# A change to a kernel

A Trainium2 kernel in raw Bass. Each change is traced through the code before it is run; then its result is given, and at the end why.

## The inputs

From the reference program:

~~~python
D_MODEL = 1024
BATCH = 1
SEQ = 256
DEPTH = 2
NORM_EPS = 1e-6
GLA_HEADS = 4
GLA_DV = D_MODEL // 8
GLA_DK = GLA_DV // 2
GLA_LOWRANK = 16
GLA_TAU = 16.0
GLA_CHUNK = 64
NSA_HEADS = 8
NSA_KV_GROUPS = 2
NSA_HEAD_DIM = D_MODEL // 16
CMP_BLOCK = 32
CMP_STRIDE = 16
CMP_HIDDEN = 4 * NSA_HEAD_DIM
SEL_BLOCK = 64
N_SELECT = 8
WINDOW = 512
Q_BLOCK = 128
D_INNER = 2 * D_MODEL
SSM_HEAD_DIM = 64
SSM_HEADS = D_INNER // SSM_HEAD_DIM
SSM_GROUPS = 4
SSM_STATE = 128
CONV_K = 4
SSM_CHUNK = 64
CONV_CH = D_INNER + 2 * SSM_GROUPS * SSM_STATE
FFN_DENSE = ((8 * D_MODEL // 3 + 127) // 128) * 128
N_EXPERTS = 8
TOP_K = 2
FFN_EXPERT = 7 * D_MODEL // 2
N_EVEN = (DEPTH + 1) // 2
N_ODD = DEPTH // 2
HYB_SPLITS = (GLA_HEADS * GLA_DK, GLA_HEADS * GLA_DK, GLA_HEADS * GLA_DV, GLA_LOWRANK, GLA_HEADS * GLA_DV,
              NSA_HEADS * NSA_HEAD_DIM, 6 * NSA_KV_GROUPS * NSA_HEAD_DIM, 3 * NSA_HEADS)
HYB_IN = sum(HYB_SPLITS)
SSM_SPLITS = (D_INNER, CONV_CH, SSM_HEADS)
def setup_inputs(seed=0):
    out = dict(first_inputs(seed))
    for name, value in second_inputs(seed + 1).items():
        if name != "x":
            out[name + "_2"] = value
    return out
def setup_inputs(seed=0):
    import zlib
    import numpy as np
    out = dict(_drawn_inputs(seed))
    spreads = {}
    factors = {'gla_gk_bias': 5.545,
     'nsa_cmp_pe': 5.256,
     'dense_mod_b': 2.887,
     'ssm_conv_b': 4.995,
     'ssm_d': 3.194,
     'moe_mod_b': 2.681,
     'gdn_norm_g_2': 8.0,
     'ffn_conv_b_2': 8.0}
    for name, (base, spread) in spreads.items():
        noise = np.random.default_rng([zlib.crc32(name.encode()), seed]).standard_normal(out[name].shape)
        drawn = base * np.exp(spread * noise) if base else spread * noise
        out[name] = __import__('jax').numpy.asarray(drawn.astype(out[name].dtype))
    for name, factor in factors.items():
        out[name] = (out[name] * factor).astype(out[name].dtype)
    return out
~~~

## The kernel

This version passes the check below. Parts that the changes do not touch are left out, as marked.

~~~python
import numpy as np
import concourse.bass as bass
from concourse import mybir
from concourse.alu_op_type import AluOpType as ALU
from contextlib import ExitStack, contextmanager
F32 = mybir.dt.float32
R32 = mybir.dt.float32r
AF = mybir.ActivationFunctionType
AX = mybir.AxisListType
D = 1024
T = 256
KC = 8
# ... lines 13 to 74 left out
    def __init__(self, book, sem, name, by=1):
        self.book, self.sem, self.name, self.by, self.n = book, sem, name, by, 0
    def up(self, event=None):
        self.n += self.by
        if event is not None:
            self.book.value[self.name, event] = self.n
        return self.sem, self.by
    def mark(self, event):
        self.book.value[self.name, event] = self.n
    def at(self, event):
        if self.book.counting:
            return self.sem, self.book.value.get((self.name, event), 1)
        return self.sem, self.book.value[self.name, event]
    def now(self):
        return self.sem, self.n
class Done:
    def then_inc(self, *sem):
        return self
DONE = Done()
NOTHING = (None, 0)
class Engine:
    def __init__(self, e):
        self.e, self.passed = e, {}
    def wait_ge(self, sem, n):
        if n > self.passed.get(sem, 0):
            self.passed[sem] = n
            if self.e:
                self.e.wait_ge(sem, n)
    def matmul(self, o, lhsT, rhs, start=True, stop=True, skip=False):
        return self.e.matmul(o, lhsT, rhs, start=start, stop=stop, skip_group_check=skip) if self.e else DONE
    def transpose(self, o, i, ident):
        n = i.shape[0]
        return self.e.transpose(o, i, ident[0:n, 0:n]) if self.e else DONE
    def activation(self, o, i, f, **kw):
        return self.e.activation(o, i, f, **kw) if self.e else DONE
    def table(self):
        return self.e.preload_act_table_set("natural_log_exp_and_others") if self.e else DONE
    def tensor_tensor(self, o, a, b, op):
        return self.e.tensor_tensor(o, a, b, op) if self.e else DONE
    def tensor_scalar(self, o, a, s1, op0, s2=None, op1=None):
        if not self.e:
            return DONE
# ... lines 117 to 122 stand in the diff
        return self.e.tensor_reduce(o, i, AX.X, op, negate=negate) if self.e else DONE
    def reciprocal(self, o, i):
        return self.e.reciprocal(o, i) if self.e else DONE
    def scan(self, o, a, b):
        return self.e.tensor_tensor_scan(o, a, b, 0.0, ALU.mult, ALU.add) if self.e else DONE
    def bn_stats(self, o, i):
        return self.e.bn_stats(o, i) if self.e else DONE
    def bn_aggr(self, o, i):
        return self.e.bn_aggr(o, i) if self.e else DONE
    def memset(self, o, v):
        return self.e.memset(o, v) if self.e else DONE
    def dma_start(self, o, i):
        return self.e.dma_start(o, i) if self.e else DONE
    def scatter_rows(self, o, rows, i):
        return self.e.indirect_dma_start(o, bass.IndirectOffsetOnAxis(ap=rows, axis=0), i, None) if self.e else DONE
    def gather_rows(self, o, i, rows):
        return self.e.indirect_dma_start(o, None, i, bass.IndirectOffsetOnAxis(ap=rows, axis=0)) if self.e else DONE
    def sem_inc(self, sem, n):
        return self.e.sem_inc(sem, n) if self.e else DONE
# ... lines 142 to 157 left out
    def __init__(self, i, t, was, signal=None, landed=NOTHING):
        self.i, self.t, self.was, self.landing, self.landed = i, t, was, signal, landed
# ... lines 160 to 164 left out
        self.now = [None] * len(self.tensors)
        self.next = 0
    def take(self, key, i=None):
        if i is None:
            i, self.next = self.next, (self.next + 1) % len(self.tensors)
        was = self.book.left.get((self.name, self.now[i]), NOTHING)
        assert self.book.counting or self.now[i] is None or was is not NOTHING, (self.now[i], key)
        self.now[i] = key
        self.book.place[self.name, key] = i
        return Place(i, self.tensors[i], was, self.landings[i] if self.landings else None)
    def of(self, key):
        i = self.book.place.get((self.name, key), 0) if self.book.counting else self.book.place[self.name, key]
        landed = self.landings[i].at(key) if self.landings else NOTHING
        return Place(i, self.tensors[i], NOTHING, None, landed)
    def leave(self, key, signal):
        self.book.left[self.name, key] = signal.now()
# ... lines 181 to 186 left out
    def take(self, key):
        i = self.numbers[self.k % len(self.numbers)]
        self.k += 1
        return self.ring.take(key, i)
# ... lines 191 to 209 left out
    def __init__(self, key, of, ks, cs, last, home=None, apart=0):
        self.apart = apart
        self.key, self.of, self.ks, self.cs, self.last, self.home = key, of, ks, cs, last, home
# ... lines 213 to 221 left out
def row_units(key, width, c0, per, last=True):
# ... lines 223 to 235 left out
class Units:
    def __init__(self, S, name, units, size, stack=None, slots=None, buffers=None, depth=NUNIT):
# ... lines 238 to 240 left out
        self.S, self.name, self.units = S, name, list(units)
# ... lines 242 to 260 left out
    def split_hi(self, e, n):
        u, S = self.units[n], self.S
# ... lines 263 to 266 left out
        e.activation(self.view(self.hi, n), u.raw(s.t), AF.Copy).then_inc(*S.a.up((self.name, "hi", n)))
    def low_signal(self, n):
        return self.S.g if n in self.on_gpsimd else self.S.v
    def split_lo(self, e, n):
        u, S = self.units[n], self.S
# ... lines 272 to 281 left out
    def columns(self, e, n, hT, hTl, o, c0=0, w=128, ready=None, idle=0):
        hi, lo = self.parts(e, n)
        idle_products(self.S.c, e, o[:, 0:128], idle)
        for k in range(KC):
            if ready:
                e.wait_ge(*ready(k))
# ... lines 288 to 303 left out
        self.gen, self.pace, self.calls, self.count, self.done = gen(self), (1, 1), 0, 0, set()
# ... lines 305 to 319 left out
class Kit:
    def __init__(self, nc, io, cn, out):
        self.nc, self.io, self.cn, self.out = nc, io, cn, out
# ... lines 323 to 326 left out
        psum = [self.ctx.enter_context(nc.psum_tensor(f"ps{i}", [128, 512], F32)) for i in range(8)]
        self.psum = self.ring("psum", psum)
        self.banks = self.pool(range(8))
        slots = self.sb("slots", [128, NSLOT, SLOT])
        self.slot = [slots[:, i, :] for i in range(NSLOT)]
        self.slots = self.ring("slots", self.slot, "weights")
        self.K = {}
# ... lines 334 to 336 left out
    def sb(self, name, shape, stack=None, dt=F32):
        return (self.ctx if stack is None else stack).enter_context(self.nc.sbuf_tensor(name, list(shape), dt))
# ... lines 339 to 344 left out
    def put(self, at, name, shape, dt=F32):
        with self.above(at) as stack:
            return self.sb(name, shape, stack, dt)
    def event_signal(self, name, by=1):
        s = Signal(self.book, self.ctx.enter_context(self.nc.semaphore(name)), name, by)
        self.signals.append(s)
        return s
# ... lines 352 to 360 left out
        self.K[name] = self.sb("k_" + (as_ or name), [128, self.cn[name].shape[1]], stack)
# ... lines 362 to 371 left out
    def load(self, e, key, src, of, pieces=None, slots=None):
# ... lines 373 to 386 left out
def norm_scalar(c, e, S, ready):
    e.wait_ge(*c.first.g.at("eps"))
    e.table()
    for h in range(2):
        e.wait_ge(*ready[h])
        e.activation(c.xn[:, h, :], c.X[:, h, :], AF.Square, accum_out=c.ssq[:, h:h + 1]).then_inc(*S.a.up())
        e.wait_ge(*S.a.now())
        e.activation(c.rst[:, h:h + 1], c.ssq[:, h:h + 1], AF.Ln, scale=1.0 / D, bias=c.eps[:, :]).then_inc(*S.a.up())
# ... lines 395 to 402 left out
def turn_tensor(c, e, S, src, ready, idle=(0, 0)):
    e.wait_ge(*c.ident_landed.at("ident"))
    for n in range(4):
        h, k0 = n // 2, n % 2 * 4
        ps = c.banks.take((S.name, "turned", n))
# ... lines 408 to 410 left out
        e.wait_ge(*ready[n * len(ready) // 4])
# ... lines 412 to 423 left out
def modulated_vector(c, e, S, name, hT, hTl, h):
    s1, s2 = c.s12[name]
    e.wait_ge(*columns_ready(c, name))
    e.wait_ge(*S.t.at(("turned", 2 * h)))
    for j in (4 * h, 4 * h + 1):
        n, i0, k, hs, x = modulated_piece(c, j)
        ps = c.psum.of((S.name, "turned", n))
        for i in range(2):
            e.tensor_scalar(x[:, i, :], ps.t[:, (i0 + i) * 128:(i0 + i + 1) * 128], s1[:, k + i:k + i + 1], ALU.mult, s2[:, k + i:k + i + 1], ALU.add).then_inc(*S.v.up(("modulated", j)))
# ... lines 433 to 438 left out
def modulated_scalar(c, e, S, name, hT, h, own_first=False):
    s1, s2 = c.s12[name]
    e.wait_ge(*columns_ready(c, name))
    def high(j):
        n, i0, k, hs, x = modulated_piece(c, j)
        e.wait_ge(*(S.v if n % 2 == 0 else S.a).at(("modulated", j)))
        e.activation(hT[:, k:k + 2, hs], x, AF.Copy).then_inc(*S.a.up(("HT", j)))
    for j in (4 * h + 2, 4 * h + 3):
# ... lines 447 to 449 left out
        ps = c.psum.of((S.name, "turned", n))
        e.wait_ge(*S.t.at(("turned", n)))
        for i in range(2):
            e.activation(x[:, i, :], ps.t[:, (i0 + i) * 128:(i0 + i + 1) * 128], AF.Identity, scale=s1[:, k + i:k + i + 1], bias=s2[:, k + i:k + i + 1]).then_inc(*S.a.up(("modulated", j)))
# ... lines 454 to 456 left out
def turned_scalar(c, e, S, hT):
    for n in range(4):
        h, k0 = n // 2, n % 2 * 4
        ps = c.psum.of((S.name, "turned", n))
        e.wait_ge(*S.t.at(("turned", n)))
        e.activation(hT[:, k0:k0 + 4, h * 128:(h + 1) * 128], ps.t[:, :].rearrange("p (a t) -> p a t", t=128), AF.Copy).then_inc(*S.a.up(("HT", n)))
# ... lines 463 to 466 left out
        ps = c.psum.of((S.name, "turned", n))
# ... lines 468 to 470 left out
def project_tensor(c, e, S, U, hi, lo, first, tiles, ready, banks=None, begin=None, after=None):
    count = len(tiles)
    o = {}
    def one(n, h):
        u_hi, u_lo = U.parts(e, first + n)
        hs = slice(h * 128, (h + 1) * 128)
        for f, g in enumerate(tiles[n]):
# ... lines 478 to 481 left out
            e.wait_ge(*ready(g))
            for i in range(2):
                cs = slice(i * 512, (i + 1) * 512)
# ... lines 485 to 488 left out
            for i in range(2):
                cs = slice(i * 512, (i + 1) * 512)
# ... lines 491 to 516 left out
def project_quarters(c, e, S, U, hi, lo, first, tiles, ready, banks=None, begin=None, after=None, hold=2):
    count = len(tiles)
    o = {}
    def one(n, h, i):
        u_hi, u_lo = U.parts(e, first + n)
        hs, cs = slice(h * 128, (h + 1) * 128), slice(i * 512, (i + 1) * 512)
        for f, g in enumerate(tiles[n]):
            start, end = n == 0 and f == 0, n == count - 1 and g == tiles[n][-1]
            e.wait_ge(*ready(g))
# ... lines 526 to 561 left out
def gated_vector(c, e, S, U, name, then):
    g = c.gates[GATE_SLOT[name]]
    c.side_v.until((name, "rows"))
    e.wait_ge(*c.side.v.at(("gate", name)))
    e.wait_ge(*S.t.at(("turned", 3)))
    for h in range(2):
        for i in range(2):
            cs = slice(i * 512, (i + 1) * 512)
# ... lines 570 to 573 left out
            e.tensor_tensor(c.xn[:, h, cs], ps.t[:, :], g[:, cs], ALU.mult).then_inc(*S.v.up())
            c.psum.leave((S.name, U.name, "sum", h, i), S.v)
            e.wait_ge(*S.v.now())
            e.tensor_tensor(c.X[:, h, cs], c.X[:, h, cs], c.xn[:, h, cs], ALU.add).then_inc(*S.v.up(("X", h)))
    S.v.mark("gated")
def first(c):
    io, K, X, xn = c.io, c.K, c.X, c.xn
    S = c.first = Stage(c, "first")
    for n in ("causal", "tie", "iota", "before", "ident"):
        c.const(n)
    ones = c.ones = c.sb("ones", [128, 128])
    parts = {
# ... lines 586 to 590 left out
        "m": [(n + "_mod_b", r128(io[n + "_mod_b"][0])) for n in ("hyb", "dense", "ssm", "moe")],
# ... lines 592 to 597 left out
                          (f"fconvb{l}", r128(io["ffn_conv_b_2"][l]))]
    parts["ln"] = [(f"ln{i}_{n}{l}", r128(io[f"ln{i}_{n}_2"][l])) for l in range(2) for i in (1, 2) for n in ("g", "b")]
    vec = c.vec = {}
    cols, count = {}, {}
    for block, ps in parts.items():
        count[block] = sum(s.shape[0] for _, s in ps)
        cols[block] = c.sb("v_" + block, [128, count[block]])
        at = 0
        for name, s in ps:
# ... lines 607 to 613 stand in the diff
    for i, n in enumerate(("hyb", "dense", "ssm", "moe")):
        s12[n] = [c.put(12 + i / 16 + j / 32, f"s{j + 1}_{n}", [128, KC]) for j in range(2)]
# ... lines 616 to 636 stand in the diff
        c.load(e, ("hyb_mod", 0), src(0, 0, 4), (4, D))
        c.load(e, ("hyb_mod", 1), src(0, 4, 4), (4, D))
        e.dma_start(X[:, :, :], io["x"][0].rearrange("(h p) d -> p h d", p=128)).then_inc(*x_landed.up("x"))
        c.load(e, ("hyb_mod", 2), src(1, 0, 4), (4, D))
        for (k, n), sig in zip(LATE, p3_landed):
            e.dma_start(p3[:, k:k + n, :], src(1, 4 + k, n)).then_inc(*sig.up("p3"))
        for n in ("causal", "tie", "iota", "before"):
            e.dma_start(K[n][:, :], c.cn[n]).then_inc(*const_landed.up("consts"))
    def rows_of(e, b):
        at = 0
        for _, s in parts[b]:
            e.dma_start(rows[b][at:at + s.shape[0], :], s).then_inc(*rows_landed[b].up("rows"))
            at += s.shape[0]
    def scalar(e):
        rows_of(e, "c")
# ... lines 652 to 658 stand in the diff
        n = count[b]
        e.wait_ge(*ps.was)
        e.wait_ge(*ident_landed.at("ident"))
        e.wait_ge(*rows_landed[b].at("rows"))
        e.transpose(ps.t[:, 0:n], rows[b][0:n, :], K["ident"]).then_inc(*S.t.up(("cols", b)))
    def turned(e, b):
        ps = c.psum.of(("cols", b))
# ... lines 666 to 698 stand in the diff
        e.tensor_scalar(sc_e[:, :], sc_e[:, :], 1.0, ALU.add).then_inc(*S.v.up())
        e.wait_ge(*S.v.now())
# ... lines 701 to 715 stand in the diff
                    x = p3[:, k - 4, :]
                else:
                    piece = ("hyb_mod", 2 * part + k // 4)
# ... lines 719 to 739 stand in the diff
    def jobs():
        for name, slot, third, which in SIDE:
# ... lines 742 to 748 stand in the diff
                free[2] = c.hyb.v.at("gated")
# ... lines 750 to 756 stand in the diff
            yield
            for n, (part, k) in enumerate(chunks):
                if n + 2 < len(chunks):
                    get(n + 2)
                yield
# ... lines 762 to 810 stand in the diff
            yield
            yield
            for n, (part, k) in enumerate(chunks):
# ... lines 814 to 832 stand in the diff
    c.side_gpsimd, c.side_vector, c.side_tensor = side_gpsimd, side_vector, side_tensor
    S.sync, S.tensor, S.vector, S.scalar, S.gpsimd = sync, tensor, vector, scalar, gpsimd
    return S
def hybrid(c):
    io, K, X, xn, vec, ones = c.io, c.K, c.X, c.xn, c.vec, c.ones
    F = c.first
    S = c.hyb = Stage(c, "hyb")
    v, a, t, g = S.v, S.a, S.t, S.g
    W = io["hyb_w_in"][0]
# ... lines 842 to 863 left out
    be, dec = c.sb("be", [128, 2, 4], ph), c.sb("dec", [128, 2, 4], ph)
# ... lines 865 to 895 left out
    Sc = c.sb("cs", [128, 2, 8, 16], pg)
# ... lines 897 to 923 left out
    def gpsimd(e):
# ... lines 925 to 928 left out
        e.dma_start(onr[:, :], io["gla_out_norm"][0].partition_broadcast(128)).then_inc(*gla_landed.up("consts"))
# ... lines 930 to 940 left out
    def tile_tensor(e, n):
# ... lines 942 to 956 left out
        ps = bk1.take(("hyb_tile", n))
# ... lines 958 to 960 left out
        if C <= n < KV0:
# ... lines 962 to 965 left out
            e.transpose(ps.t[0:64, 0:32], pe_sb[:, j, :], K["ident"]).then_inc(*t.up(("pe", j)))
    def tile_scalar(e, n):
# ... lines 968 to 977 left out
        ps = c.psum.of(("hyb_tile", n))
        x = ps.t[:, 0:256]
        if QK <= n < QK + 2:
            e.wait_ge(*t.at(("tile", n)))
            e.activation(q2[:, n - QK, :], x, AF.Copy, scale=0.125).then_inc(*a.up(("q2", n - QK)))
        elif Q <= n < C:
            e.wait_ge(*t.at(("tile", n)))
            e.activation(qT[:, n - Q, :], x, AF.Copy, scale=0.125).then_inc(*a.up(("qT", n - Q)))
        elif n in (KV0, KV1):
            j = 0 if n == KV0 else 1
            e.wait_ge(*t.at(("tile", n)))
            e.activation(kb[j][:, :], x, AF.Copy).then_inc(*a.up(("kb", j)))
        elif n in (KV0 + 1, KV1 + 1):
# ... lines 991 to 994 left out
            e.activation(vT[j][:, :], x, AF.Copy).then_inc(*a.up(("vT", j)))
# ... lines 996 to 1003 left out
        ps = None if R <= n < QK or V <= n < Q else c.psum.of(("hyb_tile", n))
# ... lines 1005 to 1085 left out
    def gla_scalar(e, n):
        if n == Z:
            e.table()
        elif n == GATES:
# ... lines 1090 to 1094 left out
            e.activation(za[:, :, :], za[:, :, :], AF.Ln, bias=1.0).then_inc(*a.up("softplus"))
# ... lines 1096 to 1100 left out
        elif GATES + 2 <= n < GATES + 4:
            for f in (n - GATES - 2,):
                for i in range(4):
                    e.activation(Ee[:, f, i * 64:(i + 1) * 64], cum[:, f, i * 64:(i + 1) * 64], AF.Exp, scale=-1.0 / 16, bias=be[:, f, i:i + 1]).then_inc(*a.up("Ee"))
    def norm_heads_scalar(e):
        sq, og8 = AT[:, :, :, :].rearrange("p g a v -> p (g a) v"), Og[:, :, :, :].rearrange("p h a v -> p (h a) v")
        e.wait_ge(*v.at(("Og", 1, 1)))
        for i in range(8):
            e.activation(sq[:, i, :], og8[:, i, :], AF.Square, accum_out=vs[:, i:i + 1]).then_inc(*a.up())
        e.wait_ge(*a.now())
        e.activation(vs[:, :], vs[:, :], AF.Ln, scale=1.0 / 128, bias=c.eps[:, :]).then_inc(*a.up())
        e.wait_ge(*a.now())
        e.activation(vs[:, :], vs[:, :], AF.Exp, scale=-0.5).then_inc(*a.up("gla_rst"))
    def scale_heads_scalar(e):
        og8 = Og[:, :, :, :].rearrange("p h a v -> p (h a) v")
        e.wait_ge(*a.at("gla_rst"))
        for i in range(8):
            e.activation(og8[:, i, :], og8[:, i, :], AF.Copy, scale=vs[:, i:i + 1]).then_inc(*a.up("Ogn"))
# ... lines 1119 to 1122 left out
    def gla_vector(e, n):
        if n == Z:
# ... lines 1125 to 1127 left out
            for f in range(2):
                e.tensor_scalar(zb[:, f, :], ps.t[:, f * 256:(f + 1) * 256], vec["gk_bias"][:, f:f + 1], ALU.add).then_inc(*v.up("zb"))
# ... lines 1130 to 1139 left out
            e.tensor_scalar(be[:, :, :], cum[:, :, :].rearrange("p f (n c) -> p f n c", c=64)[:, :, :, 63], 1.0 / 16, ALU.mult).then_inc(*v.up("be"))
# ... lines 1141 to 1182 left out
        ps = bk1.take(("hyb_vb", j))
# ... lines 1184 to 1189 left out
        ps = c.psum.of(("hyb_vb", j))
# ... lines 1191 to 1194 left out
        ps = bk1.take("hyb_gt")
# ... lines 1196 to 1201 left out
        ps = c.psum.of("hyb_gt")
# ... lines 1203 to 1219 left out
        ps = bk2.take(("nsa_hx", j))
# ... lines 1221 to 1227 left out
    def hidden_scalar(e, j):
        ps = c.psum.of(("nsa_hx", j))
        e.wait_ge(*t.at(("hx", j)))
        e.wait_ge(*v.at("zb"))
        e.activation(hx[:, j, :], ps.t[0:30, 0:256], AF.Copy).then_inc(*a.up(("hx", j)))
        c.psum.leave(("nsa_hx", j), a)
    def turn_hidden_tensor(e):
        ps = bk2.take("nsa_hid")
# ... lines 1236 to 1242 left out
        ps = c.psum.of("nsa_hid")
# ... lines 1244 to 1270 left out
        ps = bk2.take("nsa_kcT")
# ... lines 1272 to 1278 left out
        ps = bk2.take("nsa_vct")
# ... lines 1280 to 1285 left out
        ps = c.psum.of("nsa_kcT")
# ... lines 1287 to 1289 left out
        ps = c.psum.of("nsa_vct")
# ... lines 1291 to 1294 left out
        ps = [bk2.take(("nsa_Sc", gi)) for gi in range(2)]
# ... lines 1296 to 1339 left out
        ps = bk2.take("nsa_pc")
# ... lines 1341 to 1345 left out
    def turn_compressed_scalar(e):
        ps = c.psum.of("nsa_pc")
        e.wait_ge(*t.at("pc"))
        for hf in range(2):
            e.activation(PTc[hf][:, :], ps.t[:, hf * 128:(hf + 1) * 128], AF.Copy).then_inc(*a.up(("PTc", hf)))
# ... lines 1351 to 1406 left out
        ps = bkb[br].take(("nsa_p", br, hf, hd))
# ... lines 1408 to 1415 left out
        ps = c.psum.of(("nsa_p", br, hf, hd))
# ... lines 1417 to 1422 left out
        ps = bkb[br].take(("nsa_o", br, hf))
# ... lines 1424 to 1440 left out
        ps = c.psum.of(("nsa_o", br, hf))
# ... lines 1442 to 1594 left out
        c.side_banks = bs
# ... lines 1596 to 1603 left out
        project_quarters(c, e, S, O, mh, ml, 0, [[k] for k in range(8)], lambda k: v.at(("ml", k)), [[5, 6], [7, 2]], None, out_after)
        c.side_banks = c.banks
# ... lines 1606 to 1670 left out
    S.sync, S.tensor, S.vector, S.scalar, S.gpsimd = sync, tensor, vector, scalar, gpsimd
# ... lines 1672 to 1693 left out
def dense(c):
    io, X, xn = c.io, c.X, c.xn
    before = c.hyb
    S = c.dense = Stage(c, "dense")
# ... lines 1698 to 1800 left out
    S.early_vector, S.units, S.down = early_vector, U, NU
    S.sync, S.tensor, S.vector, S.scalar, S.gpsimd = sync, tensor, vector, scalar, gpsimd
    return S
def mamba(c):
    io, K, X, xn, vec, ones, gates = c.io, c.K, c.X, c.xn, c.vec, c.ones, c.gates
    before = c.dense
    S = c.mamba = Stage(c, "ssm")
    v, a, t, g = S.v, S.a, S.t, S.g
    W = io["ssm_w_in"][0]
# ... lines 1810 to 1879 left out
    bx, by, bt, bst = c.pool(range(0, 5)), c.pool([5]), c.pool([6]), c.pool([7])
# ... lines 1881 to 1923 left out
        ps = bx.take(("ssm", n))
# ... lines 1925 to 1943 left out
        ps = c.psum.of(("ssm", n))
# ... lines 1945 to 1957 left out
        ps = c.psum.of(("ssm", n))
# ... lines 1959 to 2049 left out
            e.tensor_copy(cmc[:, :, :].rearrange("p a b -> p (a b)"), ps.t[:, 64:128]).then_inc(*v.up("cols"))
# ... lines 2051 to 2118 left out
        project_tensor(c, e, S, U, yh, yl, OUT, [[k] for k in range(16)], lambda k: v.at(("yl", k // 4)), [[0, 1], [2, 3]],
                       None, lambda e, n: parts(part_tensor, e, OUT + n))
# ... lines 2121 to 2165 left out
    S.early_vector, S.units = early_vector, U
    S.sync, S.tensor, S.vector, S.scalar, S.gpsimd = sync, tensor, vector, scalar, gpsimd
    return S
def experts(c):
    io, K, X, xn, ones, gates = c.io, c.K, c.X, c.xn, c.ones, c.gates
    before = c.mamba
# ... lines 2172 to 2186 left out
    to, fro = c.sb("eto", [128, 4], ph, mybir.dt.int32), c.sb("efro", [128, 4], ph, mybir.dt.int32)
# ... lines 2188 to 2201 left out
    s1, s2 = c.s12["moe"]
# ... lines 2203 to 2221 left out
    def at(n):
        return n // PER, n % PER
# ... lines 2224 to 2237 left out
        return S is again or x in (0, NE - 1)
# ... lines 2239 to 2298 left out
        ps = ubanks.take((S.name, "hT", x, j))
# ... lines 2300 to 2305 left out
        ps = c.psum.of((S.name, "hT", x, j))
# ... lines 2307 to 2313 left out
        ps = c.psum.of((S.name, "hT", x, j))
# ... lines 2315 to 2317 left out
    def put_tensor(e, S, x):
        for hf in range(2):
            for i in range(2):
# ... lines 2321 to 2324 left out
                cs = slice(i * 512, (i + 1) * 512)
# ... lines 2326 to 2342 left out
    def use_tensor(e, S, W, n):
# ... lines 2344 to 2364 left out
        for f in range(2):
            r = 2 * d + f
            e.wait_ge(*S.v.at(("hTl", x, r // 4)))
            for i in range(2):
                cs = slice(i * 512, (i + 1) * 512)
# ... lines 2370 to 2373 left out
            for i in range(2):
                cs = slice(i * 512, (i + 1) * 512)
# ... lines 2376 to 2401 left out
    def rounded_sum_scalar(e, S, x):
        for i in range(2):
            cs = slice(i * 512, (i + 1) * 512)
            e.wait_ge(*S.v.at(("Y", x, i)))
            e.activation(Yh[:, cs], Y[:, cs], AF.Copy).then_inc(*S.a.up(("Yh", x, i)))
    def low_sum_vector(e, S, x):
        for i in range(2):
            cs = slice(i * 512, (i + 1) * 512)
# ... lines 2410 to 2488 left out
        ps = c.banks.take("moe_logits")
# ... lines 2490 to 2497 left out
        ps = c.banks.take("moe_pos")
# ... lines 2499 to 2513 left out
        ps = c.psum.of("moe_logits")
# ... lines 2515 to 2536 left out
        ps = c.psum.of("moe_pos")
# ... lines 2538 to 2560 left out
        e.tensor_copy(to[:, :], rowf[:, :]).then_inc(*v.up("to"))
# ... lines 2562 to 2571 left out
        e.tensor_tensor(gt[:, :, :], gt[:, :, :], bc(e1_[:, :], 2, 8), ALU.mult).then_inc(*v.up("gate"))
# ... lines 2573 to 2685 left out
def layer(c, l):
    io, K, X, xn, ones, vec = c.io, c.K, c.X, c.xn, c.ones, c.vec
    before = c.again if l == 0 else c.layer0
    S, F = Stage(c, f"layer{l}"), Stage(c, f"layer{l}_ffn")
# ... lines 2690 to 2700 left out
    def at(kb, name, shape, dt=F32):
        return c.put(B + kb, f"{name}{l}", shape, dt)
# ... lines 2703 to 2816 left out
    columns_landed, tables_landed, rows_landed, S.rows2_landed = [c.event_signal(f"{n}{l}_landed", 16) for n in ("columns", "tables", "norm1_rows", "norm2_rows")]
# ... lines 2818 to 3056 left out
    def part_scalar(e, what, *i):
# ... lines 3058 to 3111 left out
        if what == "p" and i[1] % 4:
# ... lines 3113 to 3117 left out
            e.activation(PT[:, hd:hd + 2, 0:hf + 1, :], ps.t[:, 0:256 * (hf + 1)].rearrange("p (a k q) -> p a k q", a=2, q=128), AF.Copy).then_inc(*a.up(("PT", hf)))
# ... lines 3119 to 3141 left out
    def part_vector(e, what, *i):
# ... lines 3143 to 3236 left out
        if what == "px":
            for h in range(2):
                hs = slice(h * 4, h * 4 + 4)
                name, x, done = ("XP", Xi, "X0") if i < 6 else ("PX", Xt, "Xt")
                ps = c.psum.of(key((name, i, h)))
                e.wait_ge(*(v.at((done, i - 1, h)) if i < 6 else a.at((done, i - 1, h))))
                e.wait_ge(*t.at((name, i, h)))
                e.tensor_tensor(flat(x[:, hs, :]), flat(x[:, hs, :]), ps.t[:, :], ALU.subtract).then_inc(*v.up((done, i, h)))
# ... lines 3245 to 3267 left out
        if what == "normed":
            hs = slice(4 * i, 4 * i + 4)
            e.wait_ge(*(v.at("og") if i else a.at("o0")))
            e.wait_ge(*t.at("o1" if i else "s1"))
# ... lines 3272 to 3352 left out
    def mix_scalar(e, ks):
        for k in ks:
            ps = c.psum.of(key("mT", k))
            e.wait_ge(*t.at(("mT", k)))
            e.activation(mh[:, k, :], ps.t[:, 0:256], AF.Copy).then_inc(*a.up(("mh", k)))
# ... lines 3358 to 3363 left out
    def post_scalar(e, which):
        e.table()
        for h in range(2):
            e.wait_ge(*v.at((which, "mv", h)))
            e.activation(rs_[:, h:h + 1], mv[:, h, 1:2], AF.Ln, bias=ln_eps[:, :]).then_inc(*a.up())
            e.wait_ge(*a.now())
            e.activation(rs_[:, h:h + 1], rs_[:, h:h + 1], AF.Exp, scale=-0.5).then_inc(*a.up((which, "rst", h)))
    def quarter_vector(e, units, h, i):
        cs = slice(i * 512, (i + 1) * 512)
        ps = c.psum.of(key(units.name, "sum", h, i))
        e.wait_ge(*t.at((units.name, "sum", h, i)))
        e.scalar_tensor_tensor(xn[:, h, cs], X[:, h, cs], ALPHA, ps.t[:, :], ALU.mult, ALU.add).then_inc(*v.up())
        c.psum.leave(key(units.name, "sum", h, i), v)
        e.wait_ge(*v.now())
        e.bn_stats(st[:, h, i, :], xn[:, h, cs]).then_inc(*v.up())
# ... lines 3379 to 3404 left out
    def post_vector(e, which, units, landed, h):
        for i in range(2):
            cs = slice(i * 512, (i + 1) * 512)
            ps = c.psum.of(key(units.name, "sum", h, i))
            e.wait_ge(*t.at((units.name, "sum", h, i)))
            e.scalar_tensor_tensor(xn[:, h, cs], X[:, h, cs], ALPHA, ps.t[:, :], ALU.mult, ALU.add).then_inc(*v.up())
            c.psum.leave(key(units.name, "sum", h, i), v)
            e.wait_ge(*v.now())
            e.bn_stats(st[:, h, i, :], xn[:, h, cs]).then_inc(*v.up())
# ... lines 3414 to 3417 left out
        for i in range(2):
            cs = slice(i * 512, (i + 1) * 512)
            e.scalar_tensor_tensor(xn[:, h, cs], xn[:, h, cs], mv[:, h, 0:1], lnr[:, 0, cs], ALU.subtract, ALU.mult).then_inc(*v.up())
            e.wait_ge(*v.now())
            e.wait_ge(*a.at((which, "rst", h)))
            e.scalar_tensor_tensor(X[:, h, cs], xn[:, h, cs], rs_[:, h:h + 1], lnr[:, 1, cs], ALU.mult, ALU.add).then_inc(*v.up((which, h, i)))
        v.mark((which, h))
    def hidden_split_scalar(e, i):
        e.wait_ge(*g.at(("h", i)))
        e.activation(fTh[:, i, :], cg[i % 3][:, :], AF.Copy).then_inc(*a.up(("fTh", i)))
# ... lines 3428 to 3435 left out
    def tensor(e):
# ... lines 3437 to 3444 left out
        for n in range(NF):
            for f in range(2):
                ps = c.banks.take(key("ffn", n, f))
                e.wait_ge(*ps.was)
                FU.columns(e, n, hF, hFl, ps.t[:, 0:256], f * 128, ready=lambda k: F.v.at(("HT", 4 + k // 2)), idle=0 if n or f else 6).then_inc(*t.up(("ffn_tile", n, f)))
# ... lines 3450 to 3480 left out
    def scalar(e):
# ... lines 3482 to 3507 left out
        for n in range(FFN_EARLY, len(FU) + AHEAD):
# ... lines 3509 to 3511 left out
            if 0 <= m < NF and m % 2:
                for f in range(2):
                    i = m - 1 + f
                    for what, x, k, r in (("cg", cg, m - 1, i), ("cu", cu, m, 22 + i)):
# ... lines 3516 to 3519 left out
                        e.activation(x[i % 3][:, :], ps.t[:, 0:256], AF.Identity, scale=w2_[:, r:r + 1], bias=wb[:, r:r + 1]).then_inc(*a.up((what, i)))
# ... lines 3521 to 3592 left out
def program(nc, io, cn, out):
# ... lines 3594 to 3596 left out
    last = stages[-1].result
    def sync(e):
        for s in stages:
            s.sync(e)
        for h in range(2):
            e.wait_ge(*last.v.at((last.x_event, h)))
# ... lines 3603 to 3634 left out
        def _(e):
            scalar(Engine(e))
        @block.gpsimd
        def _(e):
            gpsimd(Engine(e))
NAMES = ['x', 'c', 'hyb_norm', 'hyb_mod_w', 'hyb_mod_b', 'hyb_w_in', 'gla_gk_up', 'gla_gk_bias', 'gla_out_norm', 'nsa_cmp_pe',
         'nsa_cmp_w1', 'nsa_cmp_w2', 'hyb_w_out', 'dense_norm', 'dense_mod_w', 'dense_mod_b', 'dense_w_gu', 'dense_w_down',
         'ssm_norm', 'ssm_mod_w', 'ssm_mod_b', 'ssm_w_in', 'ssm_conv_w', 'ssm_conv_b', 'ssm_dt_bias', 'ssm_a_log', 'ssm_d',
         'ssm_gate_norm', 'ssm_w_out', 'moe_norm', 'moe_mod_w', 'moe_mod_b', 'moe_router', 'moe_w_gu', 'moe_w_down', 'final_norm',
# ... lines 3644 to 3650 stand in the diff
    return np.ascontiguousarray(a)
def kernel(**inputs):
    import concourse.bacc as bacc
    from concourse.bass_utils import run_bass_kernel_spmd
    nc = bacc.Bacc("TRN2", target_bir_lowering=False, num_devices=1)
    arrays, io, cn = {}, {}, {}
    for n in NAMES:
        a = laid_out(n, np.asarray(inputs[n]))
        arrays["in_" + n] = a
        io[n] = nc.dram_tensor("in_" + n, a.shape, mybir.dt.float32, kind="ExternalInput").ap()
# ... lines 3661 to 3663 left out
    out = nc.dram_tensor("out", (1, T, D), mybir.dt.float32, kind="ExternalOutput").ap()
# ... lines 3665 to 3667 left out
~~~

## The check

Each version is built for the chip and then run in the instruction-level simulator with its race detector on. The run must end, and the outputs must be finite and agree with the reference within bounds. A version can fail by a data race, a semaphore race, a deadlock, NaN or inf, wrong values, a read of memory that it has not written, or a refusal by the build. The simulator fills memory that was never written with NaN and refuses most reads of bytes that still belong to an earlier tile.

## Change 1, to the kernel above

~~~diff
--- before.py
+++ after.py
@@ -117,6 +117,8 @@
         return self.e.tensor_scalar(o, a, s1, None, op0) if op1 is None else self.e.tensor_scalar(o, a, s1, s2, op0, op1)
     def scalar_tensor_tensor(self, o, a, s, b, op0, op1):
         return self.e.scalar_tensor_tensor(o, a, s, b, op0, op1) if self.e else DONE
+    def product_sum(self, o, a, b, total):
+        return self.e.scalar_tensor_tensor(o, a, 1.0, b, ALU.mult, ALU.mult, accum_out=total) if self.e else DONE
     def tensor_copy(self, o, i):
         return self.e.tensor_copy(o, i) if self.e else DONE
     def tensor_reduce(self, o, i, op, negate=False):
@@ -607,7 +609,7 @@
             vec[name] = cols[block][:, at:at + s.shape[0]]
             at += s.shape[0]
     now, later = ("c", "a", "m"), ("b", "g0", "f0", "h0", "g1", "f1", "h1", "ln")
-    sc, sc_e = c.sb("sc", [128, KC]), c.sb("sc_e", [128, KC])
+    sc, sc_e, gcol = c.sb("sc", [128, KC]), c.sb("sc_e", [128, KC]), c.sb("gcol", [128, KC])
     c.ssq, c.rst, c.eps = c.sb("ssq", [128, 2]), c.sb("rst", [128, 2]), c.sb("eps", [128, 1])
     gates = c.gates = [c.put(4 * i, f"gate{i}", [128, D]) for i in range(3)]
     s12 = c.s12 = {}
@@ -616,21 +618,19 @@
     for l in range(2):
         for i in (1, 2):
             s12[f"ln{i}{l}"] = [vec[f"ln{i}_{n}{l}"] for n in ("g", "b")]
-    macc = c.put(12.5, "macc", [128, D])
+    scrow = c.put(12.5, "scrow", [128, D])
     beside = c.put(16.5, "beside", [128, 2, D])
     p3 = c.put(66.5, "p3", [128, 4, D])
     rows = {b: beside[:, 0, i * 128:(i + 1) * 128] for i, b in enumerate(now)}
     rows.update({b: gates[0][:, i * 128:(i + 1) * 128] for i, b in enumerate(later)})
-    accs = [gates[1], gates[2]]
     ident_landed, x_landed = c.event_signal("ident_landed", 16), c.event_signal("x_landed", 16)
     const_landed, p3_landed = c.event_signal("const_landed", 16), [c.event_signal(f"p3{i}_landed", 16) for i in range(3)]
     rows_landed = {b: c.event_signal(f"rows_{b}_landed", 16) for b in parts}
     c.ident_landed, c.x_landed, c.const_landed = ident_landed, x_landed, const_landed
     side = c.side = Stage(c, "side")
     beside_landed = [c.event_signal(f"beside{i}_landed", 16) for i in range(3)]
-    bias_landed = {n: c.event_signal(f"gate_{n}_landed", 16) for n in s12}
     W = io["hyb_mod_w"][0]
-    src = lambda part, k, n: W[k * 128:(k + n) * 128, part * D:(part + 1) * D].rearrange("(a p) n -> p a n", p=128)
+    src = lambda part, k, n: W[part, k * 128:(k + n) * 128, :].rearrange("(a p) n -> p a n", p=128)
     LATE = ((0, 2), (2, 1), (3, 1))
     def sync(e):
         e.dma_start(K["ident"][:, :], c.cn["ident"]).then_inc(*ident_landed.up("ident"))
@@ -652,7 +652,13 @@
         e.table()
         e.wait_ge(*S.v.at(("cols", "c")))
         e.activation(sc_e[:, :], vec["c"], AF.Exp, scale=-1.0).then_inc(*S.a.up("exp"))
-        for b in now[1:] + later:
+        rows_of(e, "a")
+        for i in range(2):
+            ps = c.psum.of(("scrow", i))
+            e.wait_ge(*S.t.at(("scrow", i)))
+            e.activation(scrow[:, i * 512:(i + 1) * 512], ps.t[:, :], AF.Copy).then_inc(*S.a.up("scrow"))
+            c.psum.leave(("scrow", i), S.a)
+        for b in now[2:] + later:
             rows_of(e, b)
     def turn(e, b, pool):
         ps = pool.take(("cols", b))
@@ -666,33 +672,31 @@
         e.wait_ge(*S.t.at(("cols", b)))
         e.tensor_copy(cols[b][:, :], ps.t[:, 0:count[b]]).then_inc(*S.v.up(("cols", b)))
         c.psum.leave(("cols", b), S.v)
-    def column_sums(e, sig, acc, ready, name, part, pool, ready4=NOTHING):
-        ps = pool.take(("mod", name, part))
-        e.wait_ge(*ps.was)
-        e.wait_ge(*S.g.at("ones"))
-        e.wait_ge(*ready)
-        for i in range(8):
-            if i == 4:
-                e.wait_ge(*ready4)
-            m = e.matmul(ps.t[:, i:i + 1], acc[:, i * 128:(i + 1) * 128], ones[:, 0:1])
-        m.then_inc(*sig.up(("mod", name, part)))
-    def column_done(e, tsig, vsig, name, part):
+    def spread(e, sig, name, ready, cols, pool):
+        for i in range(2):
+            ps = pool.take((*name, i))
+            e.wait_ge(*ps.was)
+            e.wait_ge(*ident_landed.at("ident"))
+            e.wait_ge(*ready)
+            for b in range(4):
+                k = 4 * i + b
+                m = e.matmul(ps.t[:, b * 128:(b + 1) * 128], cols[:, k:k + 1].to_broadcast([128, 128]), K["ident"][:, :])
+            m.then_inc(*sig.up((*name, i)))
+    def column_done(e, sig, name, part):
         s1, s2 = s12[name]
-        ps = c.psum.of(("mod", name, part))
-        e.wait_ge(*tsig.at(("mod", name, part)))
+        s_ = s1 if part else s2
+        e.wait_ge(*sig.now())
         e.wait_ge(*S.v.at(("cols", "m")))
-        s_ = s1 if part else s2
-        e.tensor_tensor(s_[:, :], ps.t[:, 0:8], vec[name + "_mod_b"][:, part * 8:part * 8 + 8], ALU.add).then_inc(*vsig.up(("mod", name, part)))
-        c.psum.leave(("mod", name, part), vsig)
+        e.tensor_tensor(s_[:, :], s_[:, :], vec[name + "_mod_b"][:, part * 8:part * 8 + 8], ALU.add).then_inc(*sig.up(("mod", name, part)))
         if part:
-            e.wait_ge(*vsig.now())
-            e.scalar_tensor_tensor(s1[:, :], s1[:, :], 1.0, vec[name + "_norm"], ALU.add, ALU.mult).then_inc(*vsig.up(("mod", name, "cols")))
+            e.wait_ge(*sig.now())
+            e.scalar_tensor_tensor(s1[:, :], s1[:, :], 1.0, vec[name + "_norm"], ALU.add, ALU.mult).then_inc(*sig.up(("mod", name, "cols")))
     def tensor(e):
-        for b in now:
+        turn(e, "c", c.banks)
+        spread(e, S.t, ("scrow",), S.v.at("sc"), sc, c.banks)
+        for b in now[1:]:
             turn(e, b, c.banks)
-        column_sums(e, S.t, accs[0], S.v.at(("acc", 0)), "hyb", 0, c.banks)
         turn_tensor(c, e, c.hyb, xn, [c.hyb.v.at(("xn", h)) for h in range(2)], (10, 0))
-        column_sums(e, S.t, accs[1], S.v.at(("acc", 1, 0)), "hyb", 1, c.banks, S.v.at(("acc", 1)))
     def vector(e):
         turned(e, "c")
         e.wait_ge(*S.a.at("exp"))
@@ -701,15 +705,14 @@
         e.reciprocal(sc_e[:, :], sc_e[:, :]).then_inc(*S.v.up())
         e.wait_ge(*S.v.now())
         e.tensor_tensor(sc[:, :], sc_e[:, :], vec["c"], ALU.mult).then_inc(*S.v.up("sc"))
-        e.wait_ge(*S.v.now())
+        e.wait_ge(*S.a.at("scrow"))
         for part in range(2):
-            held = NOTHING
             for k in range(8):
                 if part and k >= 4:
                     if k == 4:
                         for b in now[1:]:
                             turned(e, b)
-                        column_done(e, S.t, S.v, "hyb", 0)
+                        column_done(e, S.v, "hyb", 0)
                         for h in range(2):
                             norm_vector(c, e, c.hyb, h)
                     e.wait_ge(*p3_landed[max(0, k - 5)].at("p3"))
@@ -719,21 +722,11 @@
                     s = c.slots.of(piece)
                     e.wait_ge(*s.landed)
                     x = s.t[:, k % 4 * D:(k % 4 + 1) * D]
-                acc = accs[part][:, :]
-                e.wait_ge(*held)
-                if k == 0:
-                    e.tensor_scalar(acc, x, sc[:, 0:1], ALU.mult).then_inc(*S.v.up(("acc", part)))
-                elif part and k == 7:
-                    for i in range(2):
-                        cs = slice(i * 512, (i + 1) * 512)
-                        e.scalar_tensor_tensor(acc[:, cs], x[:, cs], sc[:, k:k + 1], acc[:, cs], ALU.mult, ALU.add).then_inc(*S.v.up(("acc", 1) if i else ("acc", 1, 0)))
-                else:
-                    e.scalar_tensor_tensor(acc, x, sc[:, k:k + 1], acc, ALU.mult, ALU.add).then_inc(*S.v.up(("acc", part)))
-                held = S.v.now()
+                e.product_sum(x, x, scrow[:, :], s12["hyb"][1 - part][:, k:k + 1]).then_inc(*S.v.up())
                 if k % 4 == 3 and not (part and k == 7):
                     c.slots.leave(piece, S.v)
         S.v.mark("early")
-        column_done(e, S.t, S.v, "hyb", 1)
+        column_done(e, S.v, "hyb", 1)
     def gpsimd(e):
         e.memset(ones[:, :], 1.0).then_inc(*S.g.up("ones"))
         e.memset(c.eps[:, :], EPS).then_inc(*S.g.up("eps"))
@@ -742,7 +735,7 @@
             chunks = [(p, k) for p in which for k in range(KC)]
             yield name, slot, [beside[:, 0, :], beside[:, 1, :], gates[third][:, :]], chunks
     def side_gpsimd(e, me):
-        free = [S.t.at(("cols", now[-1])), NOTHING, S.t.at(("mod", "hyb", 1))]
+        free = [S.t.at(("cols", now[-1])), NOTHING, NOTHING]
         for name, slot, bufs, chunks in jobs():
             w = io[name + "_mod_w"][0]
             if name == "moe":
@@ -750,7 +743,7 @@
             def get(n):
                 part, k = chunks[n]
                 e.wait_ge(*free[n % 3])
-                e.dma_start(bufs[n % 3], w[k * 128:(k + 1) * 128, part * D:(part + 1) * D]).then_inc(*beside_landed[n % 3].up((name, n)))
+                e.dma_start(bufs[n % 3], w[part, k * 128:(k + 1) * 128, :]).then_inc(*beside_landed[n % 3].up((name, n)))
             get(0)
             yield
             get(1)
@@ -762,49 +755,40 @@
                 free[n % 3] = side.v.at((name, n))
                 if k == KC - 1:
                     if part == 2:
-                        e.wait_ge(*free[2])
-                        if name == "hyb":
-                            e.wait_ge(*S.t.at(("cols", later[-1])))
-                        if name == "dense":
-                            e.wait_ge(*S.t.at(("mod", "hyb", 0)))
-                        e.dma_start(gates[slot][:, :], io[name + "_mod_b"][0, 2 * D:3 * D].partition_broadcast(128)).then_inc(*bias_landed[name].up("bias"))
                         yield
-                    yield
-                    yield
+                        yield
                     me.done.add((name, "rows" if part == 2 else ("cols", part)))
     def side_vector(e, me):
-        last = NOTHING
+        spread_before = NOTHING
         for name, slot, bufs, chunks in jobs():
+            s1, s2 = s12[name]
             yield
             yield
             for n, (part, k) in enumerate(chunks):
                 yield
+                e.wait_ge(*S.a.at("scrow"))
                 e.wait_ge(*beside_landed[n % 3].at((name, n)))
-                if k == 0:
-                    e.wait_ge(*last)
-                    e.tensor_scalar(macc[:, :], bufs[n % 3], sc[:, 0:1], ALU.mult).then_inc(*side.v.up((name, n)))
-                else:
-                    e.wait_ge(*side.v.at((name, n - 1)))
-                    e.scalar_tensor_tensor(macc[:, :], bufs[n % 3], sc[:, k:k + 1], macc[:, :], ALU.mult, ALU.add).then_inc(*side.v.up((name, n)))
+                if part == 2:
+                    e.wait_ge(*spread_before)
+                e.product_sum(bufs[n % 3], bufs[n % 3], scrow[:, :], (s2, s1, gcol)[part][:, k:k + 1]).then_inc(*side.v.up((name, n)))
                 if k < KC - 1:
                     continue
-                if part == 2:
-                    yield
+                if part < 2:
+                    column_done(e, side.v, name, part)
+                    me.done.add((name, ("cols", part)))
+                    continue
+                e.wait_ge(*side.v.now())
+                e.tensor_tensor(gcol[:, :], gcol[:, :], vec[name + "_mod_b"][:, 16:24], ALU.add).then_inc(*side.v.up(("gcol", name)))
                 yield
                 yield
-                if part < 2:
-                    column_done(e, side.t, side.v, name, part)
-                    last = side.t.at(("mod", name, part))
-                    me.done.add((name, ("cols", part)))
-                    continue
+                if name == "hyb":
+                    e.wait_ge(*S.t.at(("cols", later[-1])))
                 for i in range(2):
                     ps = c.psum.of(("gate", name, i))
-                    g = gates[slot][:, i * 512:(i + 1) * 512]
                     e.wait_ge(*side.t.at(("gate", name, i)))
-                    e.wait_ge(*bias_landed[name].at("bias"))
-                    e.tensor_tensor(g, g, ps.t[:, :], ALU.add).then_inc(*side.v.up(("gate", name)))
+                    e.tensor_copy(gates[slot][:, i * 512:(i + 1) * 512], ps.t[:, :]).then_inc(*side.v.up(("gate", name)))
                     c.psum.leave(("gate", name, i), side.v)
-                last = side.t.at(("gate", name, 1))
+                spread_before = side.t.at(("gate", name, 1))
                 me.done.add((name, "rows"))
     def side_tensor(e, me):
         for name, slot, bufs, chunks in jobs():
@@ -814,19 +798,12 @@
                 yield
                 if k < KC - 1:
                     continue
-                if part == 2:
-                    yield
+                if part < 2:
+                    me.done.add((name, ("cols", part)))
+                    continue
                 yield
                 yield
-                if part < 2:
-                    column_sums(e, side.t, macc, side.v.at((name, n)), name, part, c.side_banks)
-                    me.done.add((name, ("cols", part)))
-                    continue
-                for i in range(2):
-                    ps = c.side_banks.take(("gate", name, i))
-                    e.wait_ge(*ps.was)
-                    e.wait_ge(*side.v.at((name, n)))
-                    e.matmul(ps.t[:, :], ones[:, :], macc[:, i * 512:(i + 1) * 512]).then_inc(*side.t.up(("gate", name, i)))
+                spread(e, side.t, ("gate", name), side.v.at(("gcol", name)), gcol, c.side_banks)
                 me.done.add((name, "rows"))
     c.vectors_tensor = lambda e, i, pool: turn(e, later[i], pool)
     c.vectors_vector = lambda e, i: turned(e, later[i])
@@ -3644,7 +3621,9 @@
          'w_in_2', 'gdn_conv_w_2', 'gdn_a_log_2', 'gdn_dt_bias_2', 'gdn_norm_g_2', 'w_out_2', 'ln1_g_2', 'ln1_b_2', 'w_up_2',
          'ffn_conv_w_2', 'ffn_conv_b_2', 'w_down_2', 'ln2_g_2', 'ln2_b_2']
 def laid_out(name, a):
-    if name == "moe_w_gu":
+    if name in ("hyb_mod_w", "dense_mod_w", "ssm_mod_w", "moe_mod_w"):
+        a = a.reshape(1, D, 3, D).transpose(0, 2, 3, 1)
+    elif name == "moe_w_gu":
         a = a.reshape(NE, KC, 128, 14, 512).transpose(0, 3, 2, 1, 4).reshape(1, NE, 14, 128, KC * 512)
     elif name == "moe_w_down":
         a = a.reshape(NE, 7, 4, 128, D).transpose(0, 1, 3, 2, 4).reshape(1, NE, 7, 128, 4 * D)
~~~

### Trace

1. The diff, hunk by hunk.
- `product_sum`: a VectorE `scalar_tensor_tensor` with an accumulator output.
- Adds `gcol` [128, 8]. `macc` becomes `scrow`, same place (12.5) and shape. `accs` and the `bias_landed` semaphores go. `src` indexes `W[part, rows, :]`.
- `scalar`: two PSUM reads into `scrow`, between rows "a" and rows "m".
- `column_sums` becomes `spread`; `column_done` works in SBUF; the PE order changes.
- `vector`: 16 product sums into `s12["hyb"]`.
- Side jobs: first `free[2]`, DMA source, yields, gate path through `gcol`, and the copy into `gates[slot]`.
- `laid_out`: transposes four weights.

2. Layout. `a.reshape(1, D, 3, D).transpose(0, 2, 3, 1)` gives [1, 3, out, in]. `W[part, k*128:(k+n)*128, :]` puts output channel k*128+p on partition p and the 1024 inputs along the free axis. Each row is 4096 contiguous bytes, and `(a p) n -> p a n` puts block a at offset a*D, where `s.t[:, k % 4 * D:...]` reads it. All four names in `jobs()` use the new order, and all four are transposed. Shapes agree.

3. Spread arithmetic. `matmul(o, lhsT, rhs)` is lhsT.T @ rhs. With lhsT = `cols[:, k:k+1]` broadcast to 128 columns and rhs = ident, out[m, n] = cols[n, k] on every m. For i=0, k runs 0..3 into columns 0..511 of one bank; for i=1, k runs 4..7. So scrow[:, k*128+n] = sc[n, k], input channel k*128+n. Do the four default `start=True` matmuls in one bank harm each other? The Trainium skill's PSUM page says such a matmul clears written bits, not data, and nothing accumulates here, so all four blocks survive. The zero-step stationary operand still has its partitions in dim 0, is fp32 and lies in SBUF. The one increment sits on the last matmul; TensorE matmuls complete in program order by the skill's TensorE page, so it covers all four.

4. Is sc ready, and is there a cycle at the start? PE: `turn "c"`, then a wait on `S.v.at("sc")`. Vector: `turned "c"`, exp wait, reciprocal, `sc`, then `S.a.at("scrow")`. Scalar: exp, the DMAs of rows "a", then the wait on `S.t.at(("scrow", i))`. Each edge points backward. `up("scrow")` runs twice, and the book keeps the later value, so the vector waits for both halves. Rows "m" go out after the copies, and PE needs them only afterwards. No cycle.

5. Banks at the start. Assuming `c.banks` starts at 0: c→0, scrow→1 and 2, a→3, m→4, turned→5, 6, 7, 0. Bank 0 was left by `turned(e, "c")`, and the scrow banks are left on `S.a`. The old order made 3+1+4+1 = 9 takes; the new one makes 1+2+2+4 = 9, so `c.banks` stands at the same count when hybrid starts.

6. Product sums. o = a = x, fp32, written in place at the same address; b = `scrow`, also SBUF and starting at partition 0. Part 0 goes to `s12["hyb"][1]` = s2, part 1 to s1, as `s_ = s1 if part else s2` expects. k=0, 3, 7 fill columns 0, 3, 7, all distinct, so no wait is needed between them. The multiplication by 1.0, the product and the row sum give the projection. `column_done` waits `sig.now()`, which covers the column writes, then cols "m", then adds the bias, waits again and forms (s+1)*norm. The norm lies in a block turned before "m" if it is in "a", and those transfers precede `column_done` in the vector's stream.

7. The inputs are now overwritten: who reuses them? `c.slots.leave(piece, S.v)` follows the k=3 increment and, for part 0, the k=7 one. `p3` is written last at k=7, and `S.v.mark("early")` follows that increment, so a reuser waiting on "early" waits for the write as well as the read.

8. Side buffers. `free[n % 3] = side.v.at((name, n))` carries the product sum's own increment. For n=0, 1, 2 the first targets are `beside[0]` (guarded by PE's transpose of "m", which reads the rows there), `beside[1]` (nothing) and `gates[third]`. The old guard on that third was the second `column_sums`, reader of `gates[2]`; that reader is gone, so `NOTHING` fits if third is 2. The SIDE table is left out. Rows for the later blocks lie in `gates[0]`, and the old guard did not cover their transposes either.

9. `gcol`. Product sums write columns 0..7; the vector waits `now()`, adds `_mod_b[:, 16:24]`, and raises ("gcol", name). PE waits for it. Does the next gate's k=0 overwrite it too early? `e.wait_ge(*spread_before)` holds `side.t` at half 1, the last reader. Are the bias columns landed? The same vector queue passed `S.v.at(("cols", "m"))` in `column_done` for hyb; the side work that reads `sc`'s product already relied on following that stage. Closed.

10. Gate copy. `gates[slot]` may also be the job's third buffer. The last product sum there is covered by `now()` before `gcol`, and no `get` remains once the last chunk is reached. For hyb, `gates[0]` held rows for the later blocks: the wait on `S.t.at(("cols", later[-1]))` now stands on the vector. Could that cycle? Formerly gpsimd waited for the same event before the bias DMA and the vector waited for that DMA, so the dependency already existed, now one yield earlier. The schedule of those transposes is left out. Dense's old wait guarded the deleted PE read of `accs[0]`. The moe gate overwrites a tile whose hyb gate was last read in hyb's `gated_vector`, same queue and many waits earlier.

11. Yields. Each chunk costs one on all three generators; part 2 adds two on gpsimd, vector and tensor; other parts add none. They agree. Columns are done on the vector directly, and the tensor marks the same key.

12. Removed wait: `e.wait_ge(*S.g.at("ones"))` on PE. Later PE reads of `ones` need another path. `norm_scalar` waits `c.first.g.at("eps")`, which is 2 and so above "ones" at 1; the normalised rows reach PE through `c.hyb.v.at(("xn", h))`. Everything after the first real transpose is therefore ordered behind the memset. One gap stays: `turn_tensor(..., (10, 0))` issues idle products, perhaps before the `xn` wait. If they read `ones`, nothing orders that read. `turn_tensor` waits on `ident_landed` at its top, which suits products on the identity; the body of `idle_products` is left out.

13. Later rotation. Column takes by the side jobs disappear from `c.side_banks`, so rotating takes shift. Each take still waits on `ps.was`, so no overwrite follows; a new circular wait would need a bank released late, and those streams are left out. Space: `gcol` is 32 bytes and `scrow` replaces `macc`.

14. Weighing. Values, layout, buffer reuse and counts all close on printed lines. The open risks are a race in the idle products over `ones`, then a cycle from the shifted banks or the vector's wait for the last transpose. The riskiest new access is the in-place product sum on DMA buffers, closed by `free[n % 3] = side.v.at((name, n))`. The forecast is a pass.

Verdict before the run: it passes the check (chance of passing: 75 in 100).

### Result

The version failed with a semaphore race.

~~~text
SemaphoreRace: DVE (I-20433) waits for semaphore $130 beside2_landed >= 288, which can be met by Pool (I-29250) (incremented it to 288) and also by Pool (I-29256) (incremented it to 304): on hardware the wait may pass after either.
~~~

## Trying a fix

DVE waits for `beside2_landed` >= 288, the 18th transfer; Pool I-29250 brings 288, I-29256 brings 304. With likely 8 hyb chunks and 24 for each later job, slot 2 gets 2+8+8 transfers before moe, so 288 is ("ssm", 23) and 304 is ("moe", 2). `free[2]` then names the ssm product sum, but `free[2] = c.hyb.v.at("gated")` replaces it for moe, so `get(2)` waits only for an older event. The deleted `e.wait_ge(*free[2])` before the bias DMA had put Pool behind the vector's last slot 2 chunk; change 1 removed it with that DMA. Pool must wait for the old `free[2]` before it is replaced. The moe branch is the only printed reassignment that discards it; slots 0 and 1 carry their entries across jobs.

~~~diff
--- before.py
+++ after.py
@@ -740,4 +740,5 @@
             w = io[name + "_mod_w"][0]
             if name == "moe":
+                e.wait_ge(*free[2])
                 free[2] = c.hyb.v.at("gated")
             def get(n):
~~~

The moe transfer that brings 304 now follows the ssm product sum, and that sum follows the DVE wait for 288, so the increment is ordered after the wait. The new wait stands later in Pool's stream than the deleted one and names the same event, so a new cycle is unlikely. No count or space changes. What remains is a fault hidden behind this one in the moe job or in the shifted bank rotation; a pass is likely. Chance of passing: 87 in 100.

The patched version passed the check.

The run confirms that one wait removes the semaphore race, and the check found no second fault behind it; the patched version was not run on a chip. The chunk counts and the order of the jobs rest on the left-out `SIDE` table, as "likely" says of the counts. The patch cures the fault. Standing at the head of the moe job, the wait also holds `get(0)` and `get(1)`, so their overlap with ssm's last product sum is given up; only `get(2)` needs it.

## Why change 1 failed

The Trainium skill's DMA page gives the ground: with two DMAs in flight on one semaphore, a wait can pass on the later one's increments before the earlier has fully landed. A chip could then read stale bytes of the last ssm chunk. An increment that the wait did not count is safe when ordered after the wait, or after the increments that the wait counted. Before the change, Pool's wait ahead of the bias DMA supplied that order.

The trace in hindsight. Step 1 omitted the removed `e.wait_ge(*free[2])`. Step 10 dealt with the two other waits that went with the bias block, those for "hyb" and "dense", and no step dealt with this one. Step 8 treated `free[n % 3] = side.v.at((name, n))` as carrying across every reuse and looked only at the first three targets. Step 10 said that no `get` remains once the last chunk is reached; that holds within one job, but the next job's `get(2)` uses the same semaphore. Following index 2 across that boundary, past the printed reassignment under `if name == "moe":`, would have exposed the fault. Step 14 then said that buffer reuse and counts close on printed lines and named that same `free` line as closing the riskiest access. The count of `beside2_landed` does not close across that boundary, and the `free` line does not hold back moe's `get(2)`, because its entry is replaced first. The possible unordered read of `ones` in step 12 concerns lines that the patched version shares, and that version passed the check.

To carry over. When a removed block contained a wait, find every later increment it ordered, especially where a hand-over variable is reassigned between jobs. A different destination buffer does not protect a DMA semaphore that both transfers share.
